# A change to a kernel

A Trainium2 kernel in raw Bass. Each change is traced through the code before it is run; then its result is given, and at the end why.

## The inputs

From the reference program:

~~~python
D_MODEL = 2048
BATCH = 1
SEQ = 256
DEPTH = 1
D_INNER_A = 3 * D_MODEL // 2
HEAD_DIM_A = 64
N_HEADS_A = D_INNER_A // HEAD_DIM_A
N_GROUPS_A = 8
HEADS_PER_GROUP = N_HEADS_A // N_GROUPS_A
D_STATE_A = 128
CONV_A = 4
CHUNK = 256
CONV_DIM_A = D_INNER_A + 2 * N_GROUPS_A * D_STATE_A
D_S5 = D_MODEL // 2
S5_GROUP = 16
N_GROUPS_S5 = D_S5 // S5_GROUP
S5_STATE = 64
D_FF = 256 * ((8 * D_MODEL // 3 + 255) // 256)
CONV_FFN = 3
EPS = 1e-6
DT_MIN = 1e-3
DT_MAX = 1e-1
EIG_MAX = -1e-4
IN_COLS = D_INNER_A + CONV_DIM_A + N_HEADS_A + D_S5 + 2 * D_MODEL
kernel_name = "hybrid_ssd_s5_gated_convffn"
~~~

The reference program's inputs, by name, type and shape:

~~~text
x: float32 [1, 256, 2048]
norm_mix_w: float32 [1, 2048]
w_in: float32 [1, 2048, 13360]
conv_a_w: float32 [1, 4, 5120]
conv_a_b: float32 [1, 5120]
dt_bias: float32 [1, 48]
a_log: float32 [1, 48]
d_a: float32 [1, 48]
norm_a_w: float32 [1, 3072]
w_proj_a: float32 [1, 3072, 2048]
s5_lam_re: float32 [1, 64, 64]
s5_lam_im: float32 [1, 64, 64]
s5_log_dt: float32 [1, 64]
s5_b_re: float32 [1, 64, 64, 16]
s5_b_im: float32 [1, 64, 64, 16]
s5_c_re: float32 [1, 64, 16, 64]
s5_c_im: float32 [1, 64, 16, 64]
s5_d: float32 [1, 1024]
w_s5_glu: float32 [1, 1024, 4096]
w_out: float32 [1, 2048, 2048]
norm_ffn_w: float32 [1, 2048]
w_up: float32 [1, 2048, 11264]
conv_ffn_w: float32 [1, 3, 11264]
conv_ffn_b: float32 [1, 11264]
w_down: float32 [1, 5632, 2048]
norm_final_w: float32 [2048]
~~~

## The kernel

This version passes the check below. Parts that the changes do not touch are left out, as marked.

~~~python
import math
from contextlib import ExitStack
import numpy as np
import concourse.bass as bass
from concourse import mybir
F32, F32R, I32 = mybir.dt.float32, mybir.dt.float32r, mybir.dt.int32
ALU, ACTF = mybir.AluOpType, mybir.ActivationFunctionType
ds = bass.ds
P = 128
L = 256
D_MODEL, D_INNER, D_S5, D_FF = 2048, 3072, 1024, 5632
HEADS, GROUPS = 48, 8
HPG = HEADS // GROUPS
HALF = HPG // 2
# ... lines 15 to 37 left out
class Tally:
    def __init__(self, eng, sem):
        self.eng, self.sem, self.n, self.i, self.per, self.start = eng, sem, 0, None, 0, 0
    def enter(self, i, per, first=0):
        self.i, self.per, self.first, self.start = i, per, first, self.n
# ... lines 43 to 45 left out
    def begun(self, ins):
        ins.then_inc(self.sem, 1)
        self.n += 1
    def hold(self, but=0):
        n = self.n - but
        self.eng.wait_ge(self.sem, n if self.i is None else self.i * self.per + (n - self.first * self.per))
    def done(self, ins):
        self.begun(ins)
        self.hold()
def build_program(nc, a, out):
    ctx = ExitStack()
    with ctx:
        base = nc.sbuf_base + -nc.sbuf_base % 64
        room = nc.sbuf_usable_end - base
        K = 1024
        def at(name, shape, dt, off):
            size = 4 * math.prod(shape[1:])
            assert off + size <= room, (name, off, size, room)
            return nc.alloc_sbuf_tensor_at(name, shape, dt, offset=base + off)
        raw = at("raw", [P, RING, UNIT], F32, 0)
        whi = at("whi", [P, RING, UNIT], F32R, 16 * K)
        wlo = at("wlo", [P, RING, UNIT], F32R, 32 * K)
        act16 = at("act16", [P, KT, 2 * L], F32R, 48 * K)
        zx = at("zx", [P, 24, 2, L], F32, 80 * K)
        y_hl = at("y_hl", [P, 24, 2 * L], F32R, 80 * K)
        vn = at("vn", [P, KT, L], F32, 80 * K)
        nw = at("nw", [P, KT, 2 * L], F32R, 80 * K)
        ff = at("ff", [P, 60, 2 * L], F32R, 48 * K)
        gates = at("gates", [P, 32, L], F32, 128 * K)
        bc = at("bc", [P, GROUPS, 2, L], F32, 152 * K)
        xin = at("xin", [P, KT, L], F32, 152 * K)
        ub = at("ub", [P, 8, L], F32, 168 * K)
        h = at("h", [P, KT, L], F32, 168 * K)
        yb_hl = at("yb_hl", [P, 8, 2 * L], F32R, 181 * K)
        tab = [at("tab0", [P, 2, L], F32, 128 * K), at("tab1", [P, 2, L], F32, 150 * K)]
# ... lines 81 to 87 stand in the diff
        cz = at("cz", [P, 4, 2, 32], F32, 142 * K)
        cfold = at("cfold", [P, 2, S5T, 16], F32, 143 * K)
        iota = at("iota", [P, L], F32, 147 * K)
        angm = at("angm", [P, 2, L], F32, 148 * K)
        s5in = at("s5in", [P, 3, S5T], F32, 125 * K)
        craw = at("craw", [P, 2, S5T, 16], F32, 112 * K)
        ctmp = at("ctmp", [P, 2, S5T, 16], F32, 116 * K)
        s5p = at("s5p", [P, 21, S5T], F32, 120 * K)
        s5i = at("s5i", [P, S5T], I32, 123 * K)
        iotai = at("iotai", [P, L], I32, 124 * K)
        xsq = at("xsq", [P, 2, 4, L], F32, 128 * K)
        W = 176 * K
        dec = [at(f"dec{k}", [P, HALF, ML], F32, W + k * 4608) for k in range(2)]
        xst = at("xst", [P, TPG, L], F32, W + 9216)
        xtok = at("xtok", [P, 2, HPG * 64], F32, W + 12288)
        cbm = at("cbm", [P, ML], F32, W + 15360)
        mask = at("mask", [P, ML], F32, W + 16896)
        mask_in = at("mask_in", [P, ML], F32, W + 18432)
# ... lines 106 to 116 stand in the diff
        rs = at("rs", [P, L], F32, C + 8832)
        sq = at("sq", [P, 2, L], F32, 185 * K)
        sqacc = at("sqacc", [P, 2, L], F32, 187 * K)
        ones = at("ones", [P, P], F32, C + 9856)
        s5k = at("s5k", [P, 2, S5T], F32, C + 10368)
        dtp = at("dtp", [P, 3], F32, C + 10624)
        scr = nc.dram_tensor("decay_rows", (HEADS, L), F32).ap()
        psum = ctx.enter_context(nc.psum_tensor("psum", [P, 8, 512], F32))
        BU = [psum[:, b, :].rearrange("p (c n) -> p c n", c=2) for b in (4, 6)]
        YS5 = psum[:, 5, 0:L]
        CB, XP = psum[:, 4, 0:ML], [psum[:, 5, 0:ML], psum[:, 6, 0:ML]]
        YY = [psum[:, 7, 0:L], psum[:, 7, L:2 * L], psum[:, 4, 0:L]]
        NS = psum[:, 7, 0:L]
        DTT = psum[:, 5, 0:2 * HEADS].rearrange("p (s h) -> p s h", s=2)
        def sem(name):
            return ctx.enter_context(nc.semaphore(name))
        x_in, w_in, b_in = [[sem(f"{n}{k}") for k in range(4)] for n in ("x_in", "w_in", "b_in")]
        parm_in, s5_in, h_in, out_done, scr_w = map(sem, ("parm_in", "s5_in", "h_in", "out_done", "scr_w"))
        dec_in = [sem("dec_in0"), sem("dec_in1")]
        hi_ready, lo_ready, unit_used, hsum_ready, sum_ready = map(
            sem, ("hi_ready", "lo_ready", "unit_used", "hsum_ready", "sum_ready"))
        dve_step, act_step, pool_step, const_ready = map(sem, ("dve_step", "act_step", "pool_step", "const_ready"))
        xsq_used, xw_ready, xwhi_ready, xwlo_ready, hw_ready, hwhi_ready, hwlo_ready = map(
            sem, ("xsq_used", "xw_ready", "xwhi_ready", "xwlo_ready", "hw_ready", "hwhi_ready", "hwlo_ready"))
        xsq_ready, sq_ready, sqacc_ready, ns_ready, rs_ready, v_ready, vhi_ready, vlo_ready = map(
            sem, ("xsq_ready", "sq_ready", "sqacc_ready", "ns_ready", "rs_ready", "v_ready", "vhi_ready", "vlo_ready"))
# ... lines 143 to 149 stand in the diff
        tap_ready = sem("tap_ready")
        z_done, conv_done, xbc_done, staged, cb_ready, xp_ready, scan_ready, exp_ready, m_ready, y_ready = map(
            sem, ("z_done", "conv_done", "xbc_done", "staged", "cb_ready", "xp_ready", "scan_ready", "exp_ready",
                  "m_ready", "y_ready"))
        yz_ready, ysq_ready, yns_ready, yrs_ready, yv_ready, yhi_ready, ylo_ready = map(
            sem, ("yz_ready", "ysq_ready", "yns_ready", "yrs_ready", "yv_ready", "yhi_ready", "ylo_ready"))
        ga_sig, gb_sig, glu_sig, m_sum, m_hi, m_lo, conv2_done, silu2_done, f_sum, f_hi, f_lo = map(
            sem, ("ga_sig", "gb_sig", "glu_sig", "m_sum", "m_hi", "m_lo", "conv2_done", "silu2_done", "f_sum",
                  "f_hi", "f_lo"))
        block = ctx.enter_context(nc.Block())
        def col(name, n):
            return parm[:, ds(n + PARM[name], 1)]
        def sums(g, half):
            b = 2 * (g % 2)
            return psum[:, b:b + 2, half * L:half * L + L]
        @block.sync
        def _(sp):
            for c in range(4):
                sp.dma_start(xin[:, 4 * c:4 * c + 4, :], a["x"][:, 4 * c:4 * c + 4, :]).then_inc(x_in[c], 16)
                if c == 0:
                    sp.dma_start(parm[:, :], a["parm"]).then_inc(parm_in, 16)
# ... lines 171 to 184 left out
            for c in range(4):
                sp.wait_ge(v_ready, 4 + c + 1)
                sp.dma_start(out[:, 4 * c:4 * c + 4, :], vn[:, 4 * c:4 * c + 4, :]).then_inc(out_done, 16)
            sp.wait_ge(out_done, 64)
        @block.gpsimd
        def _(pool):
            step = Tally(pool, pool_step)
            G = nc.gpsimd
            nc.gpsimd.memset(ones[:, :], 1.0).then_inc(const_ready, 1)
            step.done(nc.gpsimd.memset(bz[:, :, :], 0.0))
            def load_b(blk, r):
                for g in range(2):
                    pool.dma_start(bz[32 * r + 16 * g:32 * r + 16 * g + 16, :, 64 * g:64 * g + 64],
                                   a["s5_b"][ds(blk * 8 + (2 * r + g), 1), :, :, :]
                                   .rearrange("o c k n -> (o c) k n")).then_inc(b_in[r], 16)
            def load_decay(g, half):
                rows = scr[ds(g * HPG + half * HALF, HALF), :]
                for lo, off in ((0, 0), (P, L)):
                    pool.dma_start(dec[half][:, :, off:off + L - lo],
                                   rows[:, lo:L].rearrange("(o h) n -> o h n", o=1).to_broadcast([P, HALF, L - lo])
                                   ).then_inc(dec_in[half], 16)
# ... lines 206 to 211 stand in the diff
            nc.gpsimd.affine_select(out=ident[:, :], in_=ident[:, :], compare_op=ALU.not_equal, fill=1.0, base=0,
                                    pattern=[[-1, P]], channel_multiplier=1).then_inc(const_ready, 1)
            for m, keep in ((mask, ALU.is_gt), (mask_in, ALU.is_ge)):
                step.done(nc.gpsimd.memset(m[:, :], 1.0))
                for off, width in ((0, L), (L, P)):
                    nc.gpsimd.affine_select(out=m[:, off:off + width], in_=m[:, off:off + width], compare_op=keep,
                                            fill=0.0, base=0, pattern=[[1, width]],
                                            channel_multiplier=-1).then_inc(const_ready, 1)
            def both(to, x, c, y, op0, op1):
                step.done(G.tensor_scalar(s5p[:, 20, :], x, c, None, op0))
                step.done(G.tensor_tensor(to, s5p[:, 20, :], y, op1))
            def horner(to, x, coefs):
                step.done(G.tensor_scalar(to, x, coefs[0], None, ALU.mult))
                for c in coefs[1:]:
                    both(to, to, c, x, ALU.add, ALU.mult)
            def mul(to, x, y, op=ALU.mult):
                step.done(G.tensor_tensor(to, x, y, op))
# ... lines 229 to 235 stand in the diff
            mul(s[15], lam_im, lam_im)
            G.tensor_tensor(s[14], s[14], s[15], ALU.add).then_inc(s5_square, 1)
            step.done(G.tensor_scalar(s[1], s5in[:, 2, :], -87.0, 88.0, ALU.max, ALU.min))
            step.done(G.tensor_scalar(s[2], s[1], LOG2E, MAGIC, ALU.mult, ALU.add))
            step.done(G.tensor_scalar(s[2], s[2], MAGIC, None, ALU.subtract))
            both(s[1], s[2], -LN2_HI, s[1], ALU.mult, ALU.add)
            both(s[1], s[2], -LN2_LO, s[1], ALU.mult, ALU.add)
            horner(s[3], s[1], [1.0 / math.factorial(k) for k in range(7, 0, -1)])
            step.done(G.tensor_scalar(s5i[:, :], s[2], 127.0, 8388608.0, ALU.add, ALU.mult))
            both(s[4], s[3], 1.0, s5i[:, :].bitcast(F32), ALU.add, ALU.mult)
            mul(s[6], lam_im, s[4])
            step.done(G.tensor_scalar(s[6], s[6], 1.0 / (2 * math.pi), None, ALU.mult))
            step.done(G.tensor_scalar(s[7], s[6], MAGIC, None, ALU.add))
            step.done(G.tensor_scalar(s[7], s[7], MAGIC, None, ALU.subtract))
            mul(s[6], s[6], s[7], ALU.subtract)
            G.tensor_scalar(angle, s[6], 0.5, -0.5, ALU.min, ALU.max).then_inc(th_ready, 1)
            mul(s[5], s[0], s[4])
            step.done(G.tensor_scalar(s[5], s[5], -88.0, 1.0 / 256, ALU.max, ALU.mult))
            horner(s[8], s[5], [1.0 / math.factorial(k) for k in range(6, 0, -1)])
            for _ in range(8):
                both(s[8], s[8], 2.0, s[8], ALU.add, ALU.mult)
            step.done(G.tensor_scalar(modulus, s[8], 1.0, None, ALU.add))
# ... lines 258 to 260 left out
            mul(s[12], s[8], s[12], ALU.subtract)
            mul(s[13], modulus, s[9])
            pool.wait_ge(s5_inv, 1)
            mul(s[16], s[12], s[0])
            mul(s[17], s[13], lam_im)
            mul(s[16], s[16], s[17], ALU.add)
            mul(s[16], s[16], s[15])
            mul(s[18], s[13], s[0])
            mul(s[19], s[12], lam_im)
            mul(s[18], s[18], s[19], ALU.subtract)
            mul(s[18], s[18], s[15])
            def wide(k):
                return s5p[:, k:k + 1, :].rearrange("p o j -> p j o").to_broadcast([P, S5T, 16])
            cr, ci, t0, t1 = craw[:, 0], craw[:, 1], ctmp[:, 0], ctmp[:, 1]
            mul(t0, cr, wide(16))
            mul(t1, ci, wide(18))
            mul(cfold[:, 0], t0, t1, ALU.subtract)
            mul(t0, cr, wide(18))
            mul(t1, ci, wide(16))
            step.done(G.tensor_scalar(t0, t0, -1.0, None, ALU.mult))
# ... lines 281 to 286 stand in the diff
                load_b(i + 1, 0)
                load_b(i + 1, 1)
                pool.wait_ge(bu_ready, i * 2 + 2)
# ... lines 290 to 299 stand in the diff
                    load_decay(i + 1, half)
            pool.wait_ge(unit_used, UNIT0["out"])
            pool.dma_start(h[:, :, :], a["x"]).then_inc(h_in, 16)
            for n in range(2):
                pool.wait_ge(ns_ready, n + 1)
                pool.wait_ge(sum_ready, GROUP0["out" if n == 0 else "down"])
                nc.gpsimd.memset(sqacc[:, :, :], 0.0).then_inc(sqacc_ready, 1)
                with pool.Fori(0, 8 - n) as i:
                    pool.wait_ge(sqacc_ready, i + (9 * n + 1))
                    pool.wait_ge(sq_ready, i + (8 * n + 1))
                    nc.gpsimd.tensor_tensor(sqacc[:, :, :], sqacc[:, :, :], sq[:, :, :],
                                            ALU.add).then_inc(sqacc_ready, 1)
        @block.scalar
        def _(act):
            step = Tally(act, act_step)
            fn = nc.scalar.activation
            def split_hi(n, ahead=0):
                s = n % RING
                act.wait_ge(w_in[s], ahead * (16 // RING) + 16 * (n // RING + 1))
                if n >= RING:
                    act.wait_ge(unit_used, ahead + (n - RING + 1))
                fn(whi[:, s, :], raw[:, s, :], ACTF.Copy).then_inc(hi_ready, 1)
            def take_hsum(g, end, gi=0, ui=0):
# ... lines 323 to 325 left out
                tiles = slice(0, 2 if g else 1)
                fn(hsum[:, tiles, :], sums(g, 1)[:, tiles, :], ACTF.Copy).then_inc(hsum_ready, 1)
            def root(count, to):
                step.done(fn(rs[:, :], NS, ACTF.Ln, bias=EPS, scale=1.0 / count))
                fn(rs[:, :], rs[:, :], ACTF.Exp, scale=-0.5).then_inc(to, 1)
# ... lines 331 to 333 left out
            def squares(c):
# ... lines 335 to 337 left out
                fn(xsq[:, c % 2], xin[:, 4 * c:4 * c + 4, :], ACTF.Square).then_inc(xsq_ready, 1)
            def weighed_hi(c):
                act.wait_ge(xw_ready, c + 1)
                fn(nw[:, 4 * c:4 * c + 4, 0:L], xin[:, 4 * c:4 * c + 4, :], ACTF.Copy).then_inc(xwhi_ready, 1)
# ... lines 342 to 360 left out
            def normed_hi(c):
                act.wait_ge(v_ready, c + 1)
                fn(act16[:, 4 * c:4 * c + 4, 0:L], xin[:, 4 * c:4 * c + 4, :], ACTF.Copy).then_inc(vhi_ready, 1)
            for r in range(4):
                for j in range(4):
                    split_hi(UNIT0["u"] + r * 4 + j + RING)
                    if r == 0 and j == 0:
                        act.wait_ge(dtp_in, 16)
                        fn(dtp[0:HEADS, 2:3], dtp[0:HEADS, 1:2], ACTF.Exp).then_inc(dt_exp, 1)
                        act.wait_ge(dt_in, 1)
                        fn(dtw[0:HEADS, 2, :], dtw[0:HEADS, 1, :], ACTF.Exp).then_inc(dt_exp, 1)
                    if r == 0 and j == 3:
                        act.wait_ge(th_ready, 1)
                        fn(s5p[:, 9, :], s5k[:, 0, :], ACTF.Sin, scale=TWO_PI).then_inc(sincos, 1)
                        fn(s5p[:, 10, :], s5k[:, 0, :], ACTF.Sin, scale=TWO_PI / 2).then_inc(sincos, 1)
# ... lines 376 to 381 left out
            def angles(tile):
                f = s5k[:, 0, ds(tile, 1)]
                step.begun(fn(ang[:, 0, :], iota[:, :], ACTF.Identity, scale=f))
                step.done(fn(ang[:, 1, :], iota[:, :], ACTF.Identity, scale=f, bias=0.25))
                fn(angm[:, :, :], ang[:, :, :], ACTF.Identity, bias=MAGIC).then_inc(angm_ready, 1)
            def sines(k, count):
                act.wait_ge(ang_ready, count)
                fn(tab[k][:, :, :], ang[:, :, :], ACTF.Sin, scale=-TWO_PI).then_inc(tab_ready, 1)
            def group_tap(name, i, r):
# ... lines 391 to 395 left out
                for t in range(2):
                    if name == "zx":
                        to, q = zx[:, ds(i * 4 + (r - 1 + t), 1), 1, :], i * 4 + (r - 1 + t)
                    else:
                        to, q = bc[:, ds(i * 4 + r, 1), t, :], i * 8 + (24 + 2 * r + t)
                    ins = fn(to.rearrange("p o n -> p (o n)"), cpad[:, t, 3:3 + L], ACTF.Identity,
                             scale=col("conv_a_w", q * 4 + 3), bias=col("conv_a_b", q))
                ins.then_inc(tap_ready, 1)
            def group_silu(name, i, r):
                _, per, quads, u0, g0 = phase(name)
                if name == "u":
                    return
                if name == "zx" and r % 2 == 0:
                    act.wait_ge(sum_ready, i * per + (g0 + r + 1))
                    to = zx[:, ds(i * 4 + r, 2), 0, :]
                    fn(to, to, ACTF.Silu).then_inc(z_done, 1)
                elif name == "zx":
                    act.wait_ge(conv_done, i * 2 + (r // 2 + 1))
                    act.nop(nofuse=True)
                    to = zx[:, ds(i * 4 + (r - 1), 2), 1, :]
                    fn(to, to, ACTF.Silu).then_inc(xbc_done, 1)
                else:
# ... lines 418 to 423 stand in the diff
                for r in range(per):
                    def hi(j):
                        split_hi(u0 + r * quads + j + RING, i * (per * quads))
                    before = (name, i, r - 1) if r else prev
                    last = name == "bc" and i == 1 and r == per - 1
                    group_hsum(*before)
                    hi(0)
                    if r >= 2 or not start:
                        act.wait_ge(x5_ready, blk * 4 + (r - 1))
                    sines(r % 2, blk * 4 + (r + 1))
                    hi(1)
                    group_tap(*before)
# ... lines 436 to 441 stand in the diff
            act.wait_ge(u_ready, 1)
            fn(ubs[:, :], ub[:, 0, :], ACTF.Copy).then_inc(ubs_ready, 1)
            act.wait_ge(iota_ready, 1)
            act.wait_ge(th_ready, 1)
            angles(0)
            mixer_turn("zx", 0, 0, ("u", 0, 3))
            with act.Fori(1, 6) as i:
                step.enter(i, 8, 1)
                mixer_turn("zx", i, i, ("zx", i - 1, 3))
                step.leave(6)
            mixer_turn("bc", 0, 6, ("zx", 5, 3))
            mixer_turn("bc", 1, 7, ("bc", 0, 3))
            def group_root(g):
                act.wait_ge(yns_ready, g + 1)
                root(TPG * P, yrs_ready)
            def group_hi(g):
                act.wait_ge(yv_ready, g + 1)
                fn(y_hl[:, ds(g * TPG, TPG), 0:L], zx[:, ds(g * TPG, TPG), 1, :], ACTF.Copy).then_inc(yhi_ready, 1)
            def gate_turn(i, prev):
                _, per, quads, u0, g0 = phase("gate")
                def hi(j):
                    split_hi(u0 + j + RING, i * 8)
                def decay(half):
                    act.wait_ge(scan_ready, i * 2 + (half + 1))
                    fn(dec[half][:, :, :], dec[half][:, :, :], ACTF.Exp).then_inc(exp_ready, 1)
                def stage():
                    fn(bst[:, :], bc[:, ds(i, 1), 0, :].rearrange("p o n -> p (o n)"), ACTF.Copy).then_inc(staged, 1)
                    fn(xst[:, :, :], zx[:, ds(i * TPG, TPG), 1, :], ACTF.Copy).then_inc(staged, 1)
                if prev is None:
# ... lines 471 to 473 left out
                    act.wait_ge(x5_ready, 32)
                    act.wait_ge(y5_ready, 8)
# ... lines 476 to 501 left out
                fn(zx[:, ds(i * TPG, TPG), 0, :], zx[:, ds(i * TPG, TPG), 1, :], ACTF.Square).then_inc(ysq_ready, 1)
                take_hsum(g0 + 1, u0 + 8, i * 2, i * 8)
            gate_turn(0, None)
            with act.Fori(1, GROUPS) as i:
                step.enter(i, 1, 1)
                gate_turn(i, i - 1)
                step.leave(GROUPS)
            def proj_turn(i):
                _, per, quads, u0, g0 = phase("proj")
                start = isinstance(i, int)
                for r in range(per):
                    for j in range(quads):
# ... lines 514 to 518 left out
                        if j == 3:
# ... lines 520 to 522 left out
                            fn(to, to, ACTF.Sigmoid).then_inc(ga_sig, 1)
                    if start and r == 1:
                        fn(ub[:, :, :], ub[:, :, :], ACTF.Gelu_apprx_tanh).then_inc(y5_gelu, 1)
                    take_hsum(g0 + r, u0 + (r + 1) * quads, i * per, i * (per * quads))
                    if start and r == 1:
                        act.wait_ge(y5_gelu, 1)
                        act.wait_ge(ylo_ready, 8)
                        fn(yb_hl[:, :, 0:L], ub[:, :, :], ACTF.Copy).then_inc(y5_hi, 1)
# ... lines 531 to 533 left out
            def glu_sigmoid(g):
                act.wait_ge(sum_ready, g + (GROUP0["glu"] + 1))
                fn(tsum[:, 1, :], tsum[:, 1, :], ACTF.Sigmoid).then_inc(glu_sig, 1)
            def merged_hi(g):
                act.wait_ge(m_sum, g + 1)
                fn(act16[:, ds(g, 1), 0:L], gates[:, ds(g, 1), :], ACTF.Copy).then_inc(m_hi, 1)
            def glu_turn(i, r, prev):
                _, per, quads, u0, g0 = phase("glu")
                to = gates[:, ds(i * 2 + (16 + r), 1), :]
                fn(to, to, ACTF.Sigmoid).then_inc(gb_sig, 1)
# ... lines 544 to 557 left out
            def weighed_h_hi(g):
                act.wait_ge(hw_ready, g + 1)
                act.nop(nofuse=True)
                fn(nw[:, ds(g * 2, 2), 0:L], hw[:, :, :], ACTF.Copy).then_inc(hwhi_ready, 1)
            def residual_phase(name, n, i, r, prev=None, last=False):
# ... lines 563 to 572 left out
                fn(sq[:, :, :], h[:, ds(i * (2 * per) + 2 * r, 2), :], ACTF.Square).then_inc(sq_ready, 1)
# ... lines 574 to 579 left out
            def ff_silu(g):
                act.wait_ge(conv2_done, g + 1)
                fn(tsum[:, 0, :], tsum[:, 0, :], ACTF.Silu).then_inc(silu2_done, 1)
            def ff_hi(g, skip=0):
                act.wait_ge(f_sum, g + 1)
                fn(ff[:, ds(g + skip, 1), 0:L], tsum[:, 0:1, :], ACTF.Copy).then_inc(f_hi, 1)
# ... lines 586 to 615 left out
        def _(dve):
            step = Tally(dve, dve_step)
            V = nc.vector
            def split_lo(n, ahead=0):
                s = n % RING
                dve.wait_ge(hi_ready, ahead + (n + 1))
                V.tensor_tensor(wlo[:, s, :], raw[:, s, :], whi[:, s, :], ALU.subtract).then_inc(lo_ready, 1)
            def add_halves(to, g, gi=0):
                dve.wait_ge(hsum_ready, gi + (g + 1))
                tiles = slice(0, 2 if g else 1)
                V.tensor_tensor(to, sums(g, 0)[:, tiles, :], hsum[:, tiles, :], ALU.add).then_inc(sum_ready, 1)
            def wide_rs(n):
                return rs[:, :].rearrange("p (o n) -> p o n", o=1).to_broadcast([P, n, L])
            def horner(to, x, coefs):
                step.done(V.tensor_scalar(to, x, coefs[0], None, ALU.mult))
                for c in coefs[1:]:
                    step.done(V.scalar_tensor_tensor(to, to, c, x, ALU.add, ALU.mult))
# ... lines 633 to 639 left out
            def weighed_lo(c):
                dve.wait_ge(xwhi_ready, c + 1)
                k = slice(4 * c, 4 * c + 4)
                V.tensor_tensor(nw[:, k, L:2 * L], xin[:, k, :], nw[:, k, 0:L], ALU.subtract).then_inc(xwlo_ready, 1)
# ... lines 644 to 659 left out
            def dt_inputs():
# ... lines 661 to 664 left out
                step.done(V.tensor_scalar(d[0], tsum[0:HEADS, 0, :], dtp[0:HEADS, 0:1], None, ALU.add))
                V.scalar_tensor_tensor(d[1], d[0], -1.0, d[0], ALU.mult, ALU.min).then_inc(dt_in, 1)
            def dt_quotient():
                dve.wait_ge(dt_exp, 2)
                step.done(V.tensor_scalar(d[3], d[2], 2.0, None, ALU.add))
# ... lines 670 to 674 left out
            def dt_rows():
                step.done(V.scalar_tensor_tensor(d[5], d[5], 1.0, d[3], ALU.add, ALU.mult))
                step.done(V.tensor_scalar(d[0], d[0], 0.0, None, ALU.max))
                step.done(V.scalar_tensor_tensor(d[6], d[5], 2.0, d[0], ALU.mult, ALU.add))
# ... lines 679 to 682 left out
            def normed_lo(c):
                dve.wait_ge(vhi_ready, c + 1)
                k = slice(4 * c, 4 * c + 4)
                V.tensor_tensor(act16[:, k, L:2 * L], xin[:, k, :], act16[:, k, 0:L], ALU.subtract).then_inc(vlo_ready, 1)
# ... lines 687 to 729 left out
            normed_lo(3)
            def phase(name):
                groups, quads, per = PHASES[name]
                return groups // per, per, quads, UNIT0[name], GROUP0[name]
            sin2, cos2 = [[tab[b][:, k:k + 1, :].to_broadcast([P, 2, L]) for b in range(2)] for k in range(2)]
            def s5_fractions(count):
                dve.wait_ge(angm_ready, count)
                V.scalar_tensor_tensor(ang[:, :, :], angm[:, :, :], MAGIC, ang[:, :, :], ALU.subtract,
                                       ALU.subtract).then_inc(ang_ready, 1)
            def s5_turn_back(r, count, half, first):
                if not first:
                    dve.wait_ge(x5_ready, count - 1)
                dve.wait_ge(tab_ready, count)
                dve.wait_ge(bu_ready, half)
                step.begun(V.tensor_tensor(rot1[:, :, :], BU[r % 2], cos2[r % 2], ALU.mult))
                step.begun(V.tensor_tensor(rot2[:, :, :], BU[r % 2], sin2[r % 2], ALU.mult))
            def s5_inputs():
                step.hold()
                step.begun(V.tensor_tensor(sx[:, 0, :], rot1[:, 0, :], rot2[:, 1, :], ALU.add))
                step.begun(V.tensor_tensor(sx[:, 1, :], rot1[:, 1, :], rot2[:, 0, :], ALU.subtract))
            def s5_scan(tile):
# ... lines 751 to 765 stand in the diff
                    for t in range(2):
                        src, q = cpad[:, t, off:off + L], tile + t
                        if k == taps - 1:
                            ins = V.tensor_scalar(to[t], src, col(w, q * taps + k), col(b, q), ALU.mult, ALU.add)
                        else:
                            if not (tap_done and k == taps - 2):
                                step.hold(but=1)
                            ins = V.scalar_tensor_tensor(to[t], src, col(w, q * taps + k), to[t], ALU.mult, ALU.add)
                        if k or not t:
                            step.begun(ins)
                ins.then_inc(ready, 1)
            def s5_out(blk):
                dve.wait_ge(y5_ready, blk + 1)
                to = ub[:, ds(blk, 1), :].rearrange("p o n -> p (o n)")
                V.scalar_tensor_tensor(to, to, col("s5_d", blk), YS5, ALU.mult, ALU.add).then_inc(y5_out, 1)
            def group_sums(name, i, r):
                _, per, quads, u0, g0 = phase(name)
                if name == "u":
                    u_sums(3)
                elif name == "zx" and r % 2 == 0:
# ... lines 786 to 804 left out
            def cpad_free(name, i, r):
                if name == "bc":
                    dve.wait_ge(conv_done, i * 4 + (12 + r + 1))
                elif name == "zx" and r % 2:
                    dve.wait_ge(conv_done, i * 2 + (r // 2 + 1))
            def mixer_turn(name, i, blk, prev):
                _, per, quads, u0, g0 = phase(name)
                start = prev[0] == "u"
                for r in range(per):
                    def lo(j):
                        split_lo(u0 + r * quads + j + RING, i * (per * quads))
                    before = (name, i, r - 1) if r else prev
                    last = name == "bc" and i == 1 and r == per - 1
                    tile = blk * 4 + r
                    lo(0)
                    group_sums(*before)
                    s5_turn_back(r, blk * 4 + (r + 1), blk * 2 + (r // 2 + 1), start and r == 0)
                    s5_inputs()
                    lo(1)
                    group_conv(*before)
# ... lines 825 to 851 stand in the diff
            mixer_turn("bc", 1, 7, ("bc", 0, 3))
            def group_norm(g):
                dve.wait_ge(yrs_ready, g + 1)
                for k in range(TPG):
                    x = zx[:, ds(g * TPG + k, 1), 1, :].rearrange("p o n -> p (o n)")
                    ins = V.scalar_tensor_tensor(x, x, col("norm_a", g * TPG + k), rs[:, :], ALU.mult, ALU.mult)
                ins.then_inc(yv_ready, 1)
            def group_lo(g):
                q = ds(g * TPG, TPG)
                dve.wait_ge(yhi_ready, g + 1)
                V.tensor_tensor(y_hl[:, q, L:2 * L], zx[:, q, 1, :], y_hl[:, q, 0:L],
                                ALU.subtract).then_inc(ylo_ready, 1)
            def gate_turn(i, prev):
                _, per, quads, u0, g0 = phase("gate")
                def lo(j):
                    split_lo(u0 + j + RING, i * 8)
                def scan(half):
                    dve.wait_ge(dec_in[half], i * 32 + 32)
                    for k in range(HALF):
                        ins = V.tensor_tensor_scan(dec[half][:, k, :], dec[half][:, k, :], mask[:, :], 0.0,
                                                   ALU.add, ALU.mult)
                    ins.then_inc(scan_ready, 1)
                def blocks(half):
                    dve.wait_ge(exp_ready, i * 2 + (half + 1))
                    V.tensor_tensor(dec[half][:, :, :], dec[half][:, :, :],
# ... lines 877 to 879 left out
                if prev is None:
                    group_sums("bc", 1, 3)
                    scan(0)
                    s5_out(7)
# ... lines 884 to 894 left out
                for k in range(2):
                    ins = V.tensor_tensor(
# ... lines 897 to 918 left out
                for k in range(TPG):
                    x = zx[:, ds(i * TPG + k, 1), 1, :].rearrange("p o n -> p (o n)")
                    ins = V.scalar_tensor_tensor(x, x, col("d_a", i * TPG + k), YY[k], ALU.mult, ALU.add)
# ... lines 922 to 927 left out
            with dve.Fori(1, GROUPS) as i:
                step.enter(i, 2, 1)
# ... lines 930 to 948 left out
            V.tensor_tensor(yb_hl[:, :, L:2 * L], ub[:, :, :], yb_hl[:, :, 0:L], ALU.subtract).then_inc(y5_lo, 1)
            with dve.Fori(1, 4) as i:
                step.enter(i, 2, 1)
                proj_turn(i)
                step.leave(4)
            def merge(g):
# ... lines 955 to 958 left out
                V.tensor_tensor(ga, ga, tsum[:, 0:1, :], ALU.add).then_inc(m_sum, 1)
            def merged_lo(g):
                dve.wait_ge(m_hi, g + 1)
                to = act16[:, ds(g, 1), :]
                V.tensor_tensor(to[:, :, L:2 * L], gates[:, ds(g, 1), :], to[:, :, 0:L], ALU.subtract).then_inc(m_lo, 1)
# ... lines 964 to 974 left out
            with dve.Fori(1, 8) as i:
                step.enter(i, 4, 1)
# ... lines 977 to 989 left out
            def weigh_out(g):
                dve.wait_ge(sum_ready, g + (GROUP0["down"] + 1))
                for k in (2 * g, 2 * g + 1):
                    step.begun(V.tensor_scalar(vn[:, k, :], h[:, k, :], col("norm_final", k), None, ALU.mult))
            def weighed_h_lo(g):
                dve.wait_ge(hwhi_ready, g + 1)
                to = nw[:, ds(g * 2, 2), :]
                V.tensor_tensor(to[:, :, L:2 * L], hw[:, :, :], to[:, :, 0:L], ALU.subtract).then_inc(hwlo_ready, 1)
            def residual_phase(name, i, r, prev=None, last=False):
# ... lines 999 to 1013 left out
                mul(hg, hg, hsum[:, :, :], ALU.add)
                V.tensor_tensor(hg, sums(g0 + r, 0), hg, ALU.add).then_inc(sum_ready, 1)
            residual_phase("out", 0, 0)
            residual_phase("out", 0, 1, 0)
            with dve.Fori(1, 4) as i:
                step.enter(i, 2, 1)
# ... lines 1020 to 1027 left out
            def ff_lo(g, skip=0):
                dve.wait_ge(f_hi, g + 1)
                to = ff[:, ds(g + skip, 1), :]
                V.tensor_tensor(to[:, :, L:2 * L], tsum[:, 0:1, :], to[:, :, 0:L], ALU.subtract).then_inc(f_lo, 1)
# ... lines 1032 to 1047 left out
            with dve.Fori(1, 8) as i:
                step.enter(i, 12, 1)
# ... lines 1050 to 1054 left out
            with dve.Fori(9, 22) as i:
                step.enter(i, 12, 9)
# ... lines 1057 to 1065 left out
            step.hold()
            dve.wait_ge(rs_ready, 3)
            for c in range(4):
                k = slice(4 * c, 4 * c + 4)
                V.tensor_tensor(vn[:, k, :], vn[:, k, :], wide_rs(4), ALU.mult).then_inc(v_ready, 1)
        @block.tensor
        def _(pe):
            mm = nc.tensor.matmul
            def unit(name, r, q, act, i=0):
# ... lines 1075 to 1080 left out
                for k in range(4):
# ... lines 1082 to 1085 left out
                    def cols(t):
                        return slice(k * L + t * P, k * L + t * P + P)
                    for t in tiles:
                        mm(psum[:, b + t, :], whi[:, s, cols(t)], x, start=first, stop=False)
                    for t in tiles:
                        ins = mm(psum[:, b + t, L:2 * L], wlo[:, s, cols(t)], x[:, 0:L], start=False, stop=last)
                ins.then_inc(unit_used, 1)
            def ones_sum(parts):
                for k, x in enumerate(parts):
                    ins = mm(NS, ones[:, :], x, start=k == 0, stop=k == len(parts) - 1)
                return ins
            pe.wait_ge(const_ready, 1)
            for k in range(KT):
                c = k // 4
                if k % 4 == 0:
                    pe.wait_ge(xsq_ready, c + 1)
                ins = mm(NS, ones[:, :], xsq[:, c % 2, k % 4, :], start=k == 0, stop=k == KT - 1)
                if k % 4 == 3:
                    ins.then_inc(ns_ready if c == 3 else xsq_used, 1)
            for q in range(4):
                pe.wait_ge(xwlo_ready, q + 1)
                unit("dt", 0, q, nw)
            for i in range(2):
# ... lines 1109 to 1115 stand in the diff
            ins.then_inc(dt_T, 1)
            pe.wait_ge(u_ready, 1)
            def s5_drive(blk, r, first=False):
                pe.wait_ge(ubs_ready, blk + 1)
                if not (first and r == 0):
                    pe.wait_ge(x5_ready, blk * 4 + r)
                for j in (r, r + 1):
                    pe.wait_ge(b_in[j], blk * 32 + 32)
                for k in range(2):
                    for j in (r, r + 1):
                        rows = slice(32 * j, 32 * j + 32)
# ... lines 1127 to 1137 stand in the diff
                    for q in range(4):
                        if prev is None and r == 0:
                            pe.wait_ge(vlo_ready, q + 1)
                        unit(name, r, q, act16, i)
                        if q == 0 and r % 2 == 0:
                            s5_drive(blk, r, prev is None)
                        if q == 1 and r == 0 and prev is not None:
                            s5_products(prev)
                        if prev is None and r == 1 and q == 2:
                            pe.wait_ge(dt_v, 1)
            mixer_turn("zx", 0, 0, None)
            with pe.Fori(1, 6) as i:
                mixer_turn("zx", i, i, i - 1)
            with pe.Fori(0, 2) as i:
                mixer_turn("bc", i, i + 6, i + 5)
            def group_squares(g):
                pe.wait_ge(ysq_ready, g + 1)
                ones_sum([zx[:, ds(g * TPG + t, 1), 0, :].rearrange("p o n -> p (o n)")
                          for t in range(TPG)]).then_inc(yns_ready, 1)
            def gate_turn(i, prev):
                def heads(half):
                    pe.wait_ge(m_ready, i * 2 + (half + 1))
                    for k in range(HALF):
                        hd = half * HALF + k
                        y = YY[hd // 2][64 * (hd % 2):64 * (hd % 2) + 64]
                        x = slice(64 * hd, 64 * hd + 64)
                        mm(y, xtok[:, 0, x], dec[half][:, k, 0:L], start=True, stop=False)
                        ins = mm(y[:, P:L], xtok[:, 1, x], dec[half][:, k, L:ML], start=False, stop=True)
# ... lines 1166 to 1178 left out
                mm(CB[:, 0:L], bst[:, 0:P], c, start=True, stop=True)
                mm(CB[:, L:ML], bst[:, P:L], c[:, P:L], start=True, stop=True).then_inc(cb_ready, 1)
# ... lines 1181 to 1221 left out
            for k in range(4):
                if k == 2:
                    pe.wait_ge(sq_ready, 16)
                ins = mm(NS, ones[:, :], (sqacc if k < 2 else sq)[:, k % 2, :], start=k == 0, stop=k == 3)
            ins.then_inc(ns_ready, 1)
    return nc
def _units(w):
    rows, cols = w.shape
    w = w.reshape(rows // 512, 4, P, cols // 256, 256).transpose(3, 0, 2, 1, 4)
# ... lines 1231 to 1279 left out
~~~

## The check

Each version is built for the chip and then run in the instruction-level simulator with its race detector on. The run must end, and the outputs must be finite and agree with the reference within bounds. A version can fail by a data race, a semaphore race, a deadlock, NaN or inf, wrong values, a read of memory that it has not written, or a refusal by the build. The simulator fills memory that was never written with NaN and refuses most reads of bytes that still belong to an earlier tile.

## Change 1, to the kernel above

~~~diff
--- before.py
+++ after.py
@@ -81,7 +81,8 @@
         ang = at("ang", [P, 2, L], F32, 130 * K)
         rot1 = at("rot1", [P, 2, L], F32, 132 * K)
         rot2 = at("rot2", [P, 2, L], F32, 134 * K)
-        st = [at(f"st{r}", [P, 2, L], F32, off * K) for r, off in enumerate((185, 187, 189, 136))]
+        st = [[at(f"st{r}{k}", [P, 2, L], F32, int(off * K)) for k, off in enumerate(pair)]
+              for r, pair in enumerate(((136, 199), (180.5, 182.5), (184.5, 186.5), (188.5, 190.5)))]
         bz = at("bz", [P, 2, P], F32, 138 * K)
         sx = at("sx", [P, 2, L], F32, 139 * K)
         ubs = at("ubs", [P, L], F32, 141 * K)
@@ -106,11 +107,11 @@
         ident = at("ident", [P, P], F32, W + 19968)
         dtt = at("dtt", [P, 2, HEADS], F32, W + 20480)
         dtw = at("dtw", [P, 7, L], F32, W)
+        ncz = at("ncz", [P, 4, 32], F32, W + 20864)
         C = W + 21 * K
         hw = at("hw", [P, 2, L], F32, 189 * K)
         hsum = at("hsum", [P, 2, L], F32, C)
         tsum = at("tsum", [P, 2, L], F32, C + 2048)
-        rot3 = at("rot3", [P, 2, L], F32, C + 2048)
         bst = at("bst", [P, L], F32, C + 2048)
         cpad = at("cpad", [P, 2, L + 4], F32, C + 4096)
         parm = at("parm", [P, N_PARM], F32, C + 6208)
@@ -143,7 +144,7 @@
         dtp_in, dt_in, dt_exp, dt_row, dt_T, dt_v = map(sem, ("dtp_in", "dt_in", "dt_exp", "dt_row", "dt_T", "dt_v"))
         s5_square, s5_inv, s5p_ready, u_ready, iota_ready, angm_ready = map(
             sem, ("s5_square", "s5_inv", "s5p_ready", "u_ready", "iota_ready", "angm_ready"))
-        ubs_ready = sem("ubs_ready")
+        ubs_ready, ncz_ready = sem("ubs_ready"), sem("ncz_ready")
         th_ready, sincos, bu_ready, ang_ready, tab_ready, x5_ready, y5_ready, cz_ready, y5_out, y5_gelu, y5_hi, y5_lo = map(
             sem, ("th_ready", "sincos", "bu_ready", "ang_ready", "tab_ready", "x5_ready", "y5_ready", "cz_ready",
                   "y5_out", "y5_gelu", "y5_hi", "y5_lo"))
@@ -206,6 +207,7 @@
             for r in range(4):
                 load_b(0, r)
             nc.gpsimd.memset(cz[:, :, :, :], 0.0).then_inc(const_ready, 1)
+            nc.gpsimd.memset(ncz[:, :, :], 0.0).then_inc(const_ready, 1)
             nc.gpsimd.memset(cpad[:, :, :], 0.0).then_inc(const_ready, 1)
             nc.gpsimd.iota(iotai[:, :], pattern=[[1, L]], base=0, channel_multiplier=0).then_inc(const_ready, 1)
             step.done(nc.gpsimd.memset(ident[:, :], 0.0))
@@ -229,7 +231,7 @@
             s = [s5p[:, k, :] for k in range(20)]
             lam_im, angle, modulus = s5in[:, 1, :], s5k[:, 0, :], s5k[:, 1, :]
             pool.wait_ge(s5_in, 32)
-            pool.wait_ge(const_ready, 9)
+            pool.wait_ge(const_ready, 10)
             G.tensor_copy(iota[:, :], iotai[:, :]).then_inc(iota_ready, 1)
             step.done(G.tensor_scalar(s[0], s5in[:, 0, :], EIG_MAX, None, ALU.min))
             mul(s[14], s[0], s[0])
@@ -281,6 +283,14 @@
             G.tensor_tensor(cfold[:, 1], t0, t1, ALU.subtract).then_inc(s5p_ready, 1)
             pool.wait_ge(dt_row, 1)
             pool.dma_start(scr[:, :], dtw[0:HEADS, 5, :]).then_inc(scr_w, 16)
+            def fill_c(blk):
+                for g in range(2):
+                    rows, at_g = slice(64 * g, 64 * g + 64), slice(16 * g, 16 * g + 16)
+                    G.tensor_copy(cz[rows, :, :, at_g], cfold[rows, :, ds(blk * 4, 4), :]
+                                  .rearrange("p c r n -> p r c n")).then_inc(cz_ready, 1)
+                    pool.wait_ge(cz_ready, blk * 2 + (g + 1))
+            pool.wait_ge(s5p_ready, 1)
+            fill_c(0)
             pool.wait_ge(u_ready, 4)
             with pool.Fori(0, 7) as i:
                 pool.wait_ge(bu_ready, i * 2 + 1)
@@ -290,10 +300,13 @@
                 G.tensor_copy(ubs[:, :], ub[:, ds(i + 1, 1), :].rearrange("p o n -> p (o n)")).then_inc(ubs_ready, 1)
                 load_b(i + 1, 2)
                 load_b(i + 1, 3)
+                pool.wait_ge(y5_ready, i + 1)
+                fill_c(i + 1)
             pool.wait_ge(scr_w, 16)
             pool.wait_ge(dt_v, 1)
-            for half in range(2):
-                load_decay(0, half)
+            load_decay(0, 0)
+            pool.wait_ge(y5_ready, 8)
+            load_decay(0, 1)
             with pool.Fori(0, GROUPS - 1) as i:
                 for half in range(2):
                     pool.wait_ge(y_ready, i * 2 + (half + 1))
@@ -418,6 +431,15 @@
                     act.wait_ge(conv_done, i * per + (12 + r + 1))
                     to = bc[:, ds(i * 4 + r, 1), :, :].rearrange("p o c n -> p (o c) n")
                     fn(to, to, ACTF.Silu).then_inc(xbc_done, 1)
+            def minus_c(blk, start):
+                if start:
+                    act.wait_ge(s5p_ready, 1)
+                else:
+                    act.wait_ge(y5_ready, blk)
+                for g in range(2):
+                    rows = slice(64 * g, 64 * g + 64)
+                    fn(ncz[rows, :, 16 * g:16 * g + 16], cfold[rows, 0, ds(blk * 4, 4), :], ACTF.Copy,
+                       scale=-1.0).then_inc(ncz_ready, 1)
             def mixer_turn(name, i, blk, prev):
                 _, per, quads, u0, g0 = phase(name)
                 start = prev[0] == "u"
@@ -436,6 +458,8 @@
                     if not last:
                         act.wait_ge(tab_ready, blk * 4 + (r + 1))
                         angles(blk * 4 + (r + 1))
+                    if r == 2:
+                        minus_c(blk, start)
                     hi(2)
                     group_silu(*before)
                     hi(3)
@@ -751,15 +775,11 @@
                 step.hold()
                 m = s5k[:, 1, ds(tile, 1)].to_broadcast([P, L])
                 for k in range(2):
-                    step.begun(V.tensor_tensor_scan(rot1[:, k, :], m, sx[:, k, :], 0.0, ALU.mult, ALU.add))
+                    step.begun(V.tensor_tensor_scan(sx[:, k, :], m, sx[:, k, :], 0.0, ALU.mult, ALU.add))
             def s5_turn_on(r):
                 step.hold()
-                step.begun(V.tensor_tensor(rot2[:, :, :], rot1[:, :, :], cos2[r % 2], ALU.mult))
-                step.begun(V.tensor_tensor(rot3[:, :, :], rot1[:, :, :], sin2[r % 2], ALU.mult))
-            def s5_states(r):
-                step.hold()
-                V.tensor_tensor(st[r][:, 0, :], rot2[:, 0, :], rot3[:, 1, :], ALU.subtract)
-                V.tensor_tensor(st[r][:, 1, :], rot2[:, 1, :], rot3[:, 0, :], ALU.add).then_inc(x5_ready, 1)
+                V.tensor_tensor(st[r][0][:, :, :], sx[:, :, :], cos2[r % 2], ALU.mult)
+                V.tensor_tensor(st[r][1][:, :, :], sx[:, :, :], sin2[r % 2], ALU.mult).then_inc(x5_ready, 1)
             def conv_pair(to, tile, taps, w, b, ready, tap_done=False):
                 for k in range(taps - (2 if tap_done else 1), -1, -1):
                     off = 3 - (taps - 1) + k
@@ -825,27 +845,21 @@
                     if r == 0 and start:
                         dve.wait_ge(dt_T, 1)
                         V.tensor_copy(dtt[:, :, :], DTT).then_inc(dt_v, 1)
+                        dve.wait_ge(scr_w, 16)
                     s5_scan(tile)
                     lo(2)
                     cpad_free(*before)
-                    if r == 0:
-                        if not start:
-                            s5_out(blk - 1)
-                        for g in range(2):
-                            rows = slice(64 * g, 64 * g + 64)
-                            ins = V.tensor_copy(cz[rows, :, :, 16 * g:16 * g + 16],
-                                                cfold[rows, :, ds(blk * 4, 4), :].rearrange("p c r n -> p r c n"))
-                        ins.then_inc(cz_ready, 1)
+                    if r == 0 and not start:
+                        s5_out(blk - 1)
                     s5_turn_on(r)
                     if not last:
                         s5_fractions(blk * 4 + (r + 2))
-                    s5_states(r)
                     lo(3)
             s5_fractions(1)
             dve.wait_ge(s5p_ready, 1)
             mixer_turn("zx", 0, 0, ("u", 0, 3))
             with dve.Fori(1, 6) as i:
-                step.enter(i, 4 * 8 + 2 * 5, 1)
+                step.enter(i, 4 * 6 + 2 * 5, 1)
                 mixer_turn("zx", i, i, ("zx", i - 1, 3))
                 step.leave(6)
             mixer_turn("bc", 0, 6, ("zx", 5, 3))
@@ -1109,7 +1123,7 @@
                 for r in range(2):
                     for q in range(4):
                         unit("u", r, q, nw, i)
-            pe.wait_ge(const_ready, 9)
+            pe.wait_ge(const_ready, 10)
             pe.wait_ge(dt_row, 1)
             for k in range(2):
                 ins = nc.tensor.transpose(DTT[:, k, :], dtw[0:HEADS, 6, k * P:k * P + P], ident[0:HEADS, 0:HEADS])
@@ -1127,11 +1141,13 @@
                         ins = mm(BU[j % 2][:, k, :], bz[rows, k, :], ubs[rows, :], start=True, stop=True)
                 ins.then_inc(bu_ready, 1)
             def s5_products(blk):
-                pe.wait_ge(cz_ready, blk + 1)
+                pe.wait_ge(cz_ready, blk * 2 + 2)
+                pe.wait_ge(ncz_ready, blk * 2 + 2)
                 pe.wait_ge(x5_ready, blk * 4 + 4)
-                for k in range(2):
+                for k in range(4):
                     for r in range(4):
-                        ins = mm(YS5[32 * r:32 * r + 32], cz[:, r, k, :], st[r][:, k, :], start=k == 0, stop=k == 1)
+                        c = ncz[:, r, :] if k == 3 else cz[:, r, (0, 1, 1)[k], :]
+                        ins = mm(YS5[32 * r:32 * r + 32], c, st[r][k // 2][:, (0, 1, 0, 1)[k], :], start=k == 0, stop=k == 3)
                 ins.then_inc(y5_ready, 1)
             def mixer_turn(name, i, blk, prev):
                 for r in range(4):
~~~

### Trace

1. The diff, hunk by hunk.
- `st` becomes four pairs of 2 KiB buffers: 136K/199K, 180.5K/182.5K, 184.5K/186.5K, 188.5K/190.5K.
- `ncz` [P,4,32] is added at W+20864; `rot3` goes.
- Semaphore `ncz_ready` is added.
- Pool gets a memset of `ncz`; two `const_ready` waits go from 9 to 10.
- `fill_c` moves the `cz` copy from the Vector engine to Pool, with `cz_ready` counting 2 per block; `load_decay(0, 1)` waits for `y5_ready` 8.
- `minus_c` on the Scalar engine writes `ncz` at r == 2.
- The scan runs in place in `sx`; `s5_turn_on` writes `st[r]` directly and raises `x5_ready`; `s5_states` goes.
- The Vector turn waits for `scr_w`, drops the `cz` copy, and its step count per trip becomes 4·6+10.
- `s5_products` runs four accumulating products per r.

2. Arithmetic. The old states were x0·c − x1·s and x1·c + x0·s, multiplied by `cz` 0 and 1. The new terms are k=0: cz0·(x0·c); k=1: cz1·(x1·c); k=2: cz1·(x0·s); k=3: ncz·(x1·s), with ncz = −cz0 from `scale=-1.0`. The sums agree. `start=k == 0` for r writes only quadrant r, and the Trainium skill's PSUM page says a `first_mm` clears one bank over the quadrants written, so the four groups in bank 5 do not clear each other.

3. Space. W = 180224 and C = W+21504. `dtt` ends at W+20480+384 = W+20864, where `ncz` starts; it needs 512 bytes and ends at W+21376, below C. `st[3][1]` ends at 192.5K, which is where `mask` starts (W+16896). `st[1][0]` starts at 180.5K, where `dec0` ends. `st[0][0]` occupies 136–138K, between `rot2` and `bz`. No permanent buffer is hit.

4. Can early contents of those bytes still be live? `dtw` covers 176–183K, so `st[1]` lies on rows 5 and 6. Row 5 feeds the `scr` DMA, closed by `dve.wait_ge(scr_w, 16)` at block 0, r = 0, before the r = 1 write. Row 6 feeds the transposes, closed by `dve.wait_ge(dt_T, 1)`. Pool issues the DMA before `fill_c(0)`, and its `dt_row` wait depends on nothing after the new Vector wait, so no cycle appears.

5. `st[0][1]` lies on `tsum` and `bst`, and now lives until the products of the next block. `rot3` was overwritten there every turn, so nothing in `tsum` survived a turn. Whether lines 786 to 804 use `tsum` inside a turn is not printed. For `bst`, `stage` writes `bst` and then `xst`; the printed `act.wait_ge(y5_ready, 8)` stands in the first gate turn, and `xst` at 185K already lay on old `st` buffers. The call position is left out, but both writes share that function.

6. Late writers of 180.5–192.5K. `dec1` (180.5–185K) is loaded by DMA, closed by the new `pool.wait_ge(y5_ready, 8)`. `dec0` meets no `st`. `cbm` (191–192.5K) newly meets `st[3][1]`; it follows the CB product, which reads `bst`, staged behind `y5_ready` 8 if step 5 holds. `yb_hl` and `h` come phases later.

7. `const_ready`: ones, cz, ncz, cpad, iotai, ident make 6, and four mask selects make 10. Both waits match. Is the `ncz` memset ordered before `minus_c`? Pool waits for 10 before the parameter work ending in `s5p_ready`, and `minus_c(0)` waits for that. `fill_c(0)` follows on the same queue and waits for `s5p_ready`.

8. Removed `cz_ready` from the Vector engine used to tell the tensor engine that `s5_out(blk-1)` had read YS5. What orders it now? `s5_products(blk)` waits for `x5_ready` blk·4+4; those increments follow `s5_out(blk-1)` on the Vector engine, whose queue is strict FIFO and which finishes its read before the later signalled work. The writing of `st[0]` in block blk follows `s5_out(blk-1)` and its `y5_ready` wait, so the previous products are finished. The later r values follow it too.

9. In-place `sx`. `s5_inputs` begins two writes; `s5_scan` holds for them; each scan reads and writes the same positions; `s5_turn_on` holds for both scans. The next `s5_inputs` overwrites `sx`: does it overtake the sine product? `s5_turn_back` waits `x5_ready` count−1, raised by that product. The cosine product precedes it on the same FIFO queue. `rot1` and `rot2` readers are held by `s5_scan`. Tables: `sines` waits blk·4+r−1, the tile that last read that table.

10. Step counts. Per turn: turn_back 2, inputs 2, scan 2 make 6; times 4 plus 2·5 gives the new constant 34. The Scalar count stays 8, since `angles` gives 2 per turn and `minus_c` gives none to `step`.

11. Deadlock trips. Pool trip i=0: bu 1, loads, bu 2, `ubs` for block 1, loads, then `y5_ready` 1. Tensor block 1 at r=0 runs `s5_drive(1)` with `ubs_ready` 2 and b loaded, then `s5_products(0)` with `cz_ready` 2 from `fill_c(0)` and `ncz_ready` 2 from block 0. Then `fill_c(1)` raises 3 and 4. Trip 3 waits for y5 4, met in block 4. Trip 6 waits for y5 7, met in block 7, then raises 16. `minus_c(blk)` at r=2 waits for y5 blk, met at r=0, and blocks nothing that product needs. At the end, `load_decay(0, 0)` precedes the y5 8 wait, so the Vector `scan(0)` is fed before `s5_out(7)`. The place of `s5_products(7)` is not printed; the printed `s5_out(7)` comes right after `scan(0)`.

12. Operands. The Pool copy is [64,4,2,16] on both sides, in SBUF only. `cz` overwriting waits for y5 i+1 and `ncz` for y5 blk. The Copy with an immediate scale is the ACTIVATE form func(scale·in + bias); the skill names special operand handling for Copy without details, a small doubt. Gates later overwrite `cz` and `cfold`; Pool and Scalar reads reach the Vector engine through `cz_ready`/`ncz_ready`, the products, and y5 8.

13. Weighing. No fault follows from the printed lines. The riskiest new access is `st[1]` over `dtw` and `dec1`; `dve.wait_ge(scr_w, 16)` closes the front and `pool.wait_ge(y5_ready, 8)` the back. Remaining doubt is the unprinted use of `tsum` and the first gate turn. The forecast is a pass.

Verdict before the run: it passes the check (chance of passing: 83 in 100).

### Result

The version passed the check.

## Why change 1 passed

A near version failed with a data race:

~~~text
RaceCondition: Serialization hazard (Pool instruction with Q7 core 0 reading SBUF partitions 64-79 then Pool instruction with Q7 core 4 reading SBUF partitions 64-79): the earlier instruction is Pool instruction #114 and engine Pool is only synchronized with Pool instructions through #111 when the current instruction issues; two Q7 cores both reading, or both writing, the same 16 SBUF partitions at the same time can corrupt data and hang the Pool engine (seen on trn2 hardware). Make the Pool engine wait for the earlier instruction's completion before it issues the current one.
Earlier instruction:
[cut]
~~~

From that version to this one:

~~~diff
--- before.py
+++ after.py
@@ -289,4 +289,5 @@
                     G.tensor_copy(cz[rows, :, :, at_g], cfold[rows, :, ds(blk * 4, 4), :]
                                   .rearrange("p c r n -> p r c n")).then_inc(cz_ready, 1)
+                    pool.wait_ge(cz_ready, blk * 2 + (g + 1))
             pool.wait_ge(s5p_ready, 1)
             fill_c(0)
~~~

The place where this could most easily break is `fill_c`, which moves the `cz` copy onto Pool as two half-partition copies. The copy for g=1 starts at partition 64. Its Q7 cores are counted from that start, so core 0 reads 64-79. A Pool copy over all 128 partitions, such as the `G.tensor_copy(ubs[:, :], ...)` that follows in the loop, has core 4 on 64-79.

The near version lacked only `pool.wait_ge(cz_ready, blk * 2 + (g + 1))`. Its message names core 0, then core 4, both reading 64-79, with Pool synchronized only through #111 while the earlier instruction is #114. The pair is likely `fill_c`'s g=1 copy and the next `ubs` copy, since the instruction listing is cut.

No other wait orders them: the `bu_ready` waits before the `ubs` copy come from `s5_drive`, and the products that need that fill run one block later. The added line makes Pool wait for each copy to complete. In the other direction, `pool.wait_ge(s5p_ready, 1)` stands before `fill_c(0)`, and `y5_ready` i+1 stands before later fills; those products follow `ubs_ready`.

The deciding rule, that two cores must not both read the same 16 partitions at once, comes from the message. Before the change the copy ran on Vector, so the hazard did not arise.

The trace in hindsight. The forecast was right, but no step examined which Q7 cores the half-partition Pool copies use; step 12 checked only that copy's shape, its memory and when `cz` and `cfold` may be overwritten, and no step quoted the wait inside `fill_c`. Steps 8, 9 and 11 do close real ordering risks.

Step 4 is false in "st[1] lies on rows 5 and 6": `dtw` rows are 1 KiB from 176K, so 180.5K to 184.5K also takes the second half of row 4 (180K to 181K).

Step 5 rested on left-out lines for `tsum` and the `stage` call, and step 12 left the scaled Copy open. The pass settles these for the simulator only; a chip run is not run.

To carry over. When a copy over half the partitions moves onto Pool, count its Q7 cores from its start partition, and check that a wait or an explicit drain separates it from other Pool instructions in which another core also reads, or also writes, the same 16 partitions.
